# A change to a kernel

A Trainium2 kernel in raw Bass. Each change is traced through the code before it is run; then its result is given, and at the end why.

## The inputs

From the reference program:

~~~python
D_MODEL = 1024
BATCH = 1
SEQ = 256
DEPTH = 2
EPS = 1e-6
ATT_HEAD_DIM = 64
ATT_WIDTH = D_MODEL // 2
ATT_HEADS = ATT_WIDTH // ATT_HEAD_DIM
Q_BLOCK = 128
POOL_WIDTH = D_MODEL // 4
POOL_WINDOWS = (2, 4, 8, 16)
POOL_GROUPS = len(POOL_WINDOWS)
POOL_GROUP_DIM = POOL_WIDTH // POOL_GROUPS
SSM_WIDTH = D_MODEL - ATT_WIDTH - POOL_WIDTH
SSM_GROUP_CH = 16
SSM_GROUPS = SSM_WIDTH // SSM_GROUP_CH
SSM_STATE = 64
IN_COLS = 3 * ATT_WIDTH + ATT_HEADS + POOL_WIDTH + SSM_WIDTH
IN_SPLITS = (ATT_WIDTH, 2 * ATT_WIDTH, 3 * ATT_WIDTH, 3 * ATT_WIDTH + ATT_HEADS,
             3 * ATT_WIDTH + ATT_HEADS + POOL_WIDTH)
PEER_HEADS = 8
PEER_KEYS = 128
PEER_EXPERTS = PEER_KEYS * PEER_KEYS
PEER_QDIM = 256
PEER_HALF = PEER_QDIM // 2
PEER_TOPK = 16
PEER_CHUNK = 128
kernel_name = 'hybrid_fox_pool_s5_peer'
_drawn_inputs = setup_inputs
def setup_inputs(seed: int = 0) -> dict:
    key = jax.random.key(seed)
    ks = jax.random.split(key, 26)
    L, D = DEPTH, D_MODEL
    f32 = jnp.float32
    def nrm(k, shape, scale):
        return jax.random.normal(k, shape, f32) * scale
    def gain(k, shape):
        return 1.0 + 0.05 * jax.random.normal(k, shape, f32)
    n_idx = jnp.arange(SSM_STATE, dtype=f32)
    return {
        'x': nrm(ks[0], (BATCH, SEQ, D), 1.0),
        'norm1_g': gain(ks[1], (L, D)),
        'w_in': nrm(ks[2], (L, D, IN_COLS), D ** -0.5),
        'f_bias': jax.random.uniform(ks[3], (L, ATT_HEADS), f32, 1.0, 5.0),
        'q_gain': gain(ks[4], (L, ATT_HEAD_DIM)),
        'k_gain': gain(ks[5], (L, ATT_HEAD_DIM)),
        'pool_w': nrm(ks[6], (L, POOL_GROUPS, POOL_GROUP_DIM, POOL_GROUP_DIM), POOL_GROUP_DIM ** -0.5),
        'pool_scale': gain(ks[7], (L, POOL_WIDTH)),
        'ssm_a_re': -0.5 + 0.01 * jax.random.normal(ks[8], (L, SSM_GROUPS, SSM_STATE), f32),
        'ssm_a_im': math.pi * n_idx + 0.01 * jax.random.normal(ks[9], (L, SSM_GROUPS, SSM_STATE), f32),
        'ssm_log_dt': jax.random.uniform(ks[10], (L, SSM_GROUPS), f32, math.log(1e-3), math.log(1e-1)),
        'ssm_b_re': nrm(ks[11], (L, SSM_GROUPS, SSM_STATE, SSM_GROUP_CH), (2 * SSM_GROUP_CH) ** -0.5),
        'ssm_b_im': nrm(ks[12], (L, SSM_GROUPS, SSM_STATE, SSM_GROUP_CH), (2 * SSM_GROUP_CH) ** -0.5),
        'ssm_c_re': nrm(ks[13], (L, SSM_GROUPS, SSM_GROUP_CH, SSM_STATE), 0.5),
        'ssm_c_im': nrm(ks[14], (L, SSM_GROUPS, SSM_GROUP_CH, SSM_STATE), 0.5),
        'ssm_d': gain(ks[15], (L, SSM_WIDTH)),
        'glu_w': nrm(ks[16], (L, SSM_WIDTH, SSM_WIDTH), SSM_WIDTH ** -0.5),
        'glu_b': nrm(ks[17], (L, SSM_WIDTH), 0.01),
        'out_norm_g': gain(ks[18], (L, D)),
        'w_out': nrm(ks[19], (L, D, D), D ** -0.5),
        'norm2_g': gain(ks[20], (L, D)),
        'peer_wq': nrm(ks[21], (L, D, PEER_HEADS * PEER_QDIM), D ** -0.5),
        'peer_keys': nrm(ks[22], (L, PEER_HEADS, 2, PEER_KEYS, PEER_HALF), PEER_HALF ** -0.5),
        'peer_u': nrm(ks[23], (L, PEER_EXPERTS, D), D ** -0.5),
        'peer_v': nrm(ks[24], (L, PEER_EXPERTS, D), PEER_HEADS ** -0.5),
    }
def setup_inputs(seed=0):
    import zlib
    import numpy as np
    out = dict(_drawn_inputs(seed))
    spreads = {}
    factors = {'ssm_a_re': 6.416, 'glu_b': 5.617}
    for name, (base, spread) in spreads.items():
        noise = np.random.default_rng([zlib.crc32(name.encode()), seed]).standard_normal(out[name].shape)
        drawn = base * np.exp(spread * noise) if base else spread * noise
        out[name] = __import__('jax').numpy.asarray(drawn.astype(out[name].dtype))
    for name, factor in factors.items():
        out[name] = (out[name] * factor).astype(out[name].dtype)
    return out
~~~

## The kernel

This version passes the check below. Parts that the changes do not touch are left out, as marked.

~~~python
from contextlib import ExitStack
import numpy as np
import concourse.bass as bass
from concourse import mybir
F32 = mybir.dt.float32
U32 = mybir.dt.uint32
ALU = mybir.AluOpType
ACT = mybir.ActivationFunctionType
AX = mybir.AxisListType
P = 128
D = 1024
KD = D // P
SEQ = 256
TILES = SEQ // P
# ... lines 15 to 17 left out
HEADS, DH = 8, 64
PAIRS = HEADS // 2
WINDOWS = (2, 4, 8, 16)
GROUPS, STATE, GCH = 16, 64, 16
SB = GROUPS * STATE // P
# ... lines 23 to 25 left out
PICKS = PH * TOPK
SLOTS = 12
GRP = 4
QUADS = PICKS // GRP
# ... lines 30 to 36 stand in the diff
for _name, _w in (("ident", P), ("mask", P), ("ones", P), ("band", 4 * P), ("prev", 64), ("first", 64),
                  ("iota", TOPK), ("minus", HEADS), ("eps", 1)):
    CONST[_name] = (_at, _at + _w)
    _at += _w
# ... lines 41 to 43 left out
for _name, _w in (("g1", 8), ("qg", 1), ("kg", 1), ("pscale", 2), ("dskip", 2), ("glub", 2), ("og", 8),
                  ("fbias", 1), ("wf", KD * HEADS), ("gluw", 512), ("poolw", 256), ("cre", SB * BCH),
                  ("cim", SB * BCH), ("g2", D)):
# ... lines 47 to 51 left out
for _name, _w in (("are", SB), ("aim", SB), ("ldt", SB), ("bre", SB * BCH), ("bim", SB * BCH)):
    TAB[_name] = (_at, _at + _w)
    _at += _w
TAB_W = _at
CHUNKS = 20
CH_SSM, CH_POOL, CH_Q, CH_K, CH_V, CH_OUT, CH_ROUTE = 0, 1, 2, 4, 6, 8, 12
CHUNK_W = KD * 256 + 256
MIX = (("normA",), ("normT",), ("u",), ("pf",), ("bu",), ("qkv0", "scan"), ("qkv1", "backA"),
# ... lines 60 to 75 stand in the diff
    order = [("mix", s, 0) if type(s) is str else ("mix",) + s for s in MIX0]
    for n in range(STEPS):
        if n == 0:
            rows = [(0, r) for r in ROUTES] + [(1, r) for r in MIX1]
        else:
            rows = [(n + 1, r) for r in MIX + ROUTES] if n + 1 < STEPS else []
        at = 0
        for quad in range(QUADS):
            order.append(("open", n, quad))
            if quad == 0 and n:
# ... lines 86 to 92 stand in the diff
ORDER = script()
def in_slot(n, i):
    return (n == 0 and i < CH_ROUTE) or (n == 1 and i < CH_OUT)
def chunk_order():
    first = {"u": CH_SSM, "pf": CH_POOL, "qkv": CH_Q, "out": CH_OUT, "route": CH_ROUTE}
    order = []
    for kind, a, b in ORDER:
        name = a.rstrip("0123456789") if kind == "mix" else ""
        if name in first:
            order.append((b, first[name] + int(a[len(name):] or 0)))
# ... lines 103 to 123 left out
def trunk(nc, x, consts, small, tabs, weights, experts, out):
    ctx = ExitStack()
    with ctx:
# ... lines 127 to 133 left out
        ring = sb("ring", [P, 2, CHUNK_W])
# ... lines 135 to 138 left out
        W = [sb(f"work{i}", [P, D]) for i in range(4)]
        rot = sb("rot", [P, 2, SB, P])
        carry = sb("carry", [P, 2, SB])
        base = sb("base", [P, 24, SB])
        bT = sb("bT", [P, 2, 2, P])
# ... lines 144 to 146 left out
        uT = sb("uT", [P, TILES, 2, P])
        sT = sb("sT", [P, 2, P])
        hT1 = h2[:, 1, :].rearrange("p (a b) -> p a b", a=KD)
        gl = W[2][:, 0:768].rearrange("p (a b c) -> p a b c", a=3, b=2)
        up = sb("up", [P, TILES, 256])
        qTz = sb("qTz", [P, TILES, PAIRS, 2, P])
        kT = sb("kT", [P, PAIRS, SEQ])
        V = sb("V", [P, TILES, HEADS * DH])
        cT = sb("cT", [P, SEQ])
        def fg_(n):
            where = slot[0:HEADS, 0, :] if n == 1 else W[2][0:HEADS, :]
# ... lines 158 to 163 stand in the diff
            return (1, PB[:, 0, :], PB[:, 3, :]) if n == 1 else (0, PB[:, 3, :], PX[:, 1, :])
        prob = W[2][:, 0:512].rearrange("p (a b) -> p a b", a=2)
        probT = W[2][:, 512:1024].rearrange("p (a b) -> p a b", a=2)
        att_s = sb("att_s", [P, 3, HEADS])
# ... lines 168 to 170 left out
        qTs = W[2][:, 0:512].rearrange("p (a b) -> p a b", a=2)
        sc = W[2][:, 512:1024].rearrange("p (a b) -> p a b", a=2)
# ... lines 173 to 183 left out
        gate = sb("gate", [P, 2, PICKS])
        ge = sb("ge", [P, 7, 2, GRP])
        diag = sb("diag", [P, DIAGS, P])
        acc = ctx.enter_context(nc.psum_tensor("acc", [P, 2, 512], F32))
# ... lines 188 to 194 stand in the diff
                 "qkrms_ready", "qkn_ready", "qkT_psum", "qkT_ready", "v_ready", "logits_psum", "nmax_ready",
                 "exp_ready", "prob_ready", "probT_psum", "probT_ready", "pv_psum", "attT_ready",
                 "pool_psum", "pool_ready", "mix_psum", "mixT_ready", "sq_ready", "norm_psum", "norm_rms",
                 "merged_ready", "x1_ready", "sumsq_x1", "rms_x1", "h2_ready", "h2T_psum",
# ... lines 199 to 201 left out
        S = {name: sem(name) for name in names}
# ... lines 203 to 207 left out
        def s_(name, rows=P):
            a, b = SMALL[name]
            return sml[0:rows, a:b]
        def t_(name):
            a, b = TAB[name]
            return tabp[:, a:b]
        def b_bar_(l):
            return W[0] if l else W[1]
        ident, ones, eps = c_("ident"), c_("ones"), c_("eps")
        def run(pieces, opened, closed):
            for kind, a, b in ORDER:
                if kind == "open":
                    opened(a, b)
                elif kind == "close":
                    closed(a, b)
                elif a in pieces:
# ... lines 224 to 229 stand in the diff
            sp.dma_start(cst[:, :], consts).then_inc(S["cst_in"], 16)
            sp.dma_start(xs[:, 0, :], x[0]).then_inc(S["x_in0"], 16)
            sp.dma_start(tabp[:, :], tabs[0]).then_inc(S["tab_in"], 16)
            sp.dma_start(sml[:, :], small[0]).then_inc(S["small_in0"], 16)
            for i in range(CH_ROUTE):
                sp.dma_start(slot[:, i, :], weights[0, i, :, 0:KD * 256]).then_inc(chunk_in[i], 16)
                if i == 1:
                    sp.dma_start(xs[:, 1, :], x[1]).then_inc(S["x_in1"], 16)
# ... lines 238 to 247 stand in the diff
                sp.dma_start(ring[:, c % 2, 0:w], weights[n // TILES, i, :, 0:w]).then_inc(S[f"ring_in{c % 2}"], 16)
            for n in range(2, STEPS):
                for half in range(2):
                    cols = slice(half * 512, half * 512 + 512)
                    sp.wait_ge(S["drained"], 2 * n + half + 1)
                    sp.dma_start(out[n - 2, :, cols], xs[:, n % 2, cols]).then_inc(S["out_written"], 16)
            sp.wait_ge(S["out_written"], 64)
        @block.gpsimd
        def _(pool):
            chain = [0]
            def link(ins):
                chain[0] += 1
                ins.then_inc(S["pool_chain"], 1)
                pool.wait_ge(S["pool_chain"], chain[0])
            def lag(ins):
                chain[0] += 1
                ins.then_inc(S["pool_chain"], 1)
                if chain[0] > 1:
                    pool.wait_ge(S["pool_chain"], chain[0] - 1)
            def tt(o, a, b, op):
                return pool.tensor_tensor(o, a, b, op)
            def scaled(o, a, number, b, op):
                t = base[:, 16:18, :] if len(a.shape) == 3 else base[:, 3, :]
                link(pool.tensor_scalar(t, a, number, None, op))
                link(tt(o, t, b, ALU.mult))
            pool.memset(qTz[:, :, :, :, :], 0.0)
            pool.memset(cT[:, :], 0.0).then_inc(S["zeroed"], 1)
            def gather(n, quad):
                if quad % 4 == 0:
                    pool.wait_ge(S["routed"], PH * n + quad // 4 + 1)
                for e in range(GRP * quad, GRP * quad + GRP):
                    E = PICKS * n + e
                    if E < SLOTS:
                        pool.wait_ge(S["chunk_used"], max(uses(0, E), uses(1, E) if in_slot(1, E) else 0))
                        pool.wait_ge(S["qkT_ready"], 2)
# ... lines 283 to 289 left out
                        in_offset=bass.IndirectOffsetOnAxis(ap=idx[:, n % 2, e:e + 1], axis=0),
                    ).then_inc(landed[E % SLOTS], 16)
            b = lambda i: base[:, i, :]
            are, aim = t_("are"), t_("aim")
# ... lines 294 to 332 stand in the diff
                    lag(tt(uim, uim, t0, ALU.mult))
# ... lines 334 to 339 stand in the diff
                link(tt(b(13), b(13), Pi, ALU.add))
                link(tt(b(12), b(12), Pr, ALU.add))
                link(tt(b(16), b(12), are, ALU.mult))
                link(tt(b(17), b(13), aim, ALU.mult))
                link(tt(b(18), b(13), are, ALU.mult))
                link(tt(b(19), b(12), aim, ALU.mult))
                link(tt(b(16), b(16), b(17), ALU.add))
                link(tt(b(18), b(18), b(19), ALU.subtract))
                pool.wait_ge(S["inverse_ready"], l + 1)
                link(tt(b(16), b(16), b(23), ALU.mult))
                link(tt(b(17), b(18), b(23), ALU.mult))
                link(pool.tensor_scalar(b(20), R, 1.0, None, ALU.add))
            def b_bar(l):
                if l:
                    pool.wait_ge(S["rms_x1"], TILES)
                else:
                    pool.wait_ge(S["qkss_ready"], 1)
                cre = b(16).rearrange("p (j f) -> p f j", f=2).unsqueeze(3).to_broadcast([P, 2, 4, BCH])
                cim = b(17).rearrange("p (j f) -> p f j", f=2).unsqueeze(3).to_broadcast([P, 2, 4, BCH])
                v4 = lambda a: a.rearrange("p (f j c) -> p f j c", f=2, j=4)
                q = [b_bar_(l)[:, i * 256:i * 256 + 256] for i in range(4)]
                link(tt(v4(q[0]), v4(t_("bre")), cre, ALU.mult))
                link(tt(v4(q[1]), v4(t_("bim")), cim, ALU.mult))
                link(tt(v4(q[2]), v4(t_("bre")), cim, ALU.mult))
# ... lines 364 to 404 stand in the diff
            chain = [0]
            def link(ins):
                chain[0] += 1
                ins.then_inc(S["act_chain"], 1)
                act.wait_ge(S["act_chain"], chain[0])
            counts = {}
            def told(ins, name):
                counts[name] = counts.get(name, 0) + 1
                ins.then_inc(S[name], 1)
                act.wait_ge(S[name], counts[name])
            act.wait_ge(S["cst_in"], 16)
            def rms(n, ready, count, col, sumsq, done):
                act.wait_ge(S[ready], count)
                told(act.activation(W[1][:, :], xs[:, n % 2, :], ACT.Square, scale=D ** -0.5,
# ... lines 419 to 421 left out
            def normA(n):
                if n == TILES:
                    act.wait_ge(S["rot_ready"], 2)
                if n < TILES:
# ... lines 426 to 431 stand in the diff
                link(act.activation(fg[:, 1, :], fg[:, 0, :], ACT.Abs))
# ... lines 433 to 443 stand in the diff
            def glu(n):
                act.wait_ge(S["glu_psum"], n + 1)
                for hf in range(2):
                    ins = act.activation(gl[:, 1, hf, :], PX[:, 0, 256 + hf * P:256 + hf * P + P], ACT.Tanh,
                                         scale=0.25, bias=hglub[:, hf:hf + 1])
                told(ins, "sig_ready")
            def qkn(n):
# ... lines 451 to 458 left out
            def qkT(n):
                act.wait_ge(S["chunk_used"], uses(n, CH_V + 1))
                told(act.copy(V[:, n % 2, :], PB[:, qk_banks(n)[0] + 2, :]), "v_ready")
            def evict(n, h):
                H = HEADS * n + h
                w = P * (n % 2 + 1)
                act.wait_ge(S["probT_psum"], H + 1)
                if H >= 2:
                    act.wait_ge(S["pv_psum"], H - 1)
                told(act.copy(probT[:, h % 2, 0:w], PB[:, h % 2, 0:w]), "probT_ready")
            def att(n, i):
                w = P * (n % 2 + 1)
                for h in (2 * i - 2, 2 * i - 1):
                    if h >= 0:
                        evict(n, h)
                for h in (2 * i, 2 * i + 1):
                    if h < HEADS:
                        H = HEADS * n + h
# ... lines 477 to 479 left out
                        told(act.activation(prob[:, h % 2, 0:w], PX[:, h % 2, 0:w], ACT.Exp,
                                            bias=att_s[:, 0, h:h + 1], accum_out=att_s[:, 1, h:h + 1]), "exp_ready")
            def pool_(n):
                act.wait_ge(S["pool_psum"], n + 1)
                told(act.copy(h2[:, n % 2, 512:768], PB[:, 3, 0:256]), "pool_ready")
            def sq(n):
                act.wait_ge(S["attT_ready"], n + 1)
                link(act.activation(W[1][:, 0:512], h2[:, n % 2, 0:512], ACT.Square, scale=(HEADS * DH) ** -0.5))
                act.wait_ge(S["mixT_ready"], n + 1)
# ... lines 489 to 492 left out
            def merge(n):
# ... lines 494 to 498 left out
            def h2T(n):
# ... lines 500 to 503 left out
            def rp(n, h=0):
# ... lines 505 to 520 left out
            def weigh(n, quad):
                G = QUADS * n + quad
# ... lines 523 to 525 left out
                act.wait_ge(S["w_ready"], G + 1)
                for i in range(GRP - ((n, quad) in BY_VECTOR)):
                    d = by_tensor(GRP * G + i)
                    if d >= DIAGS:
# ... lines 530 to 536 stand in the diff
            chain = [0]
            def link(ins):
                chain[0] += 1
                ins.then_inc(S["dve_chain"], 1)
                dve.wait_ge(S["dve_chain"], chain[0])
            counts = {}
            def told(ins, name):
                counts[name] = counts.get(name, 0) + 1
                ins.then_inc(S[name], 1)
                dve.wait_ge(S[name], counts[name])
            def tt(o, a, b, op):
                return dve.tensor_tensor(o, a, b, op)
            def lag(ins):
                chain[0] += 1
                ins.then_inc(S["dve_chain"], 1)
                if chain[0] > 1:
                    dve.wait_ge(S["dve_chain"], chain[0] - 1)
            def inverse(n):
                dve.wait_ge(S["tab_in"], 16 * (n // TILES + 1))
                lag(tt(base[:, 22, :], t_("are"), t_("are"), ALU.mult))
# ... lines 557 to 562 stand in the diff
                if n == TILES:
                    dve.wait_ge(S["bT_psum"], 2)
                dve.wait_ge(S["rms_x"], n + 1)
                link(dve.reciprocal(st[:, 4:5], st[:, 1:2]))
                told(dve.tensor_scalar(W[0][:, :], xs[:, n % 2, :], st[:, 4:5], None, ALU.mult), "xn_ready")
            def normT(n):
                if n % TILES == 0:
                    dve.wait_ge(S[f"small_in{n // TILES}"], 16)
                for half in range(2):
                    dve.wait_ge(S["xT_psum"], 2 * n + half + 1)
                    g = s_("g1")[:, 4 * half:4 * half + 4].unsqueeze(2).to_broadcast([P, 4, P])
                    told(tt(hT_(n)[:, 4 * half:4 * half + 4, :], PX[:, half, :].rearrange("p (a b) -> p a b", a=4), g,
                       ALU.mult), "hT_ready")
            def u(n):
                if n % TILES == 0:
                    link(dve.tensor_scalar(ncim[:, :], s_("cim"), -1.0, None, ALU.mult))
# ... lines 579 to 590 stand in the diff
                dve.wait_ge(S["ln_ready"], n + 1)
                link(dve.scalar_tensor_tensor(fg[:, 4, :], fg[:, 0, :], 0.0, fg[:, 3, :], ALU.min, ALU.subtract))
                told(dve.tensor_tensor_scan(cT[0:HEADS, t * P:t * P + P], ones[0:HEADS, :], fg[:, 4, :],
                                            cT[0:HEADS, P - 1:P] if t else 0.0, ALU.mult, ALU.add), "c_ready")
            w3 = [w[:, :].rearrange("p (a b) -> p a b", a=SB) for w in W]
            cos_, sin_ = rot[:, 0, :, :], rot[:, 1, :, :]
            def bu(n):
# ... lines 598 to 609 stand in the diff
                        part = W[r][:, b * P:b * P + P]
                        ins = dve.tensor_tensor_scan(part, base[:, 20, b:b + 1].to_broadcast([P, P]), part,
# ... lines 612 to 620 stand in the diff
                link(tt(w3[1], w3[1], w3[0], ALU.add))
                link(dve.tensor_copy(carry[:, 0, :], w3[3][:, :, P - 1]))
                told(dve.tensor_copy(carry[:, 1, :], w3[1][:, :, P - 1]), "states_ready")
            def y_(n):
                dve.wait_ge(S["y_psum"], n + 1)
                y = gl[:, 2, :, :]
                for hf in range(2):
                    ins = dve.scalar_tensor_tensor(gl[:, 2, hf, :], uT[:, n % 2, hf, :], s_("dskip")[:, hf:hf + 1],
                                                   PX[:, 0, hf * P:hf * P + P], ALU.mult, ALU.add)
# ... lines 630 to 636 left out
            def glu(n):
# ... lines 638 to 640 left out
            def qkn(n):
# ... lines 642 to 650 left out
            def qkT(n):
# ... lines 652 to 658 left out
            def norm_prob(n, h):
                w = P * (n % 2 + 1)
                dve.wait_ge(S["exp_ready"], HEADS * n + h + 1)
# ... lines 662 to 664 left out
            def att(n, i):
                w = P * (n % 2 + 1)
                heads = [h for h in (2 * i, 2 * i + 1) if h < HEADS]
                for h in heads:
                    dve.wait_ge(S["logits_psum"], HEADS * n + h + 1)
# ... lines 670 to 673 left out
                if not heads:
                    dve.wait_ge(S["pv_psum"], HEADS * (n + 1))
                    told(dve.tensor_copy(h2[:, n % 2, 0:512], PB[:, 2, :]), "attT_ready")
            def mixp(n):
# ... lines 678 to 683 left out
            def merge(n):
# ... lines 685 to 692 left out
            def x1_(n):
                dve.wait_ge(S["chunk_used"], uses(n, CH_OUT + 3))
                x1 = xs[:, n % 2, :]
# ... lines 696 to 700 left out
            def top16(pairs, after=None):
                step = lag if len(pairs) == 2 else link
# ... lines 703 to 748 left out
            def drain(n):
# ... lines 750 to 752 left out
                for half in range(2):
                    x_half = xs[:, n % 2, half * 512:half * 512 + 512]
                    told(tt(x_half, x_half, acc[:, half, :], ALU.add), "drained")
            def ge_(i, G):
                return ge[:, i, G % 2, :]
            def dots(n, quad):
                G = QUADS * n + quad
                d, sq, arg, dg = (ge_(i, G) for i in range(4))
# ... lines 761 to 770 left out
            def weigh(n, quad):
                G = QUADS * n + quad
# ... lines 773 to 776 left out
                told(dve.scalar_tensor_tensor(w, ge_(4, G), 1.0, ge_(3, G), ALU.add, ALU.mult), "w_ready")
                if (n, quad) in BY_VECTOR:
                    E = GRP * G + GRP - 1
                    if by_vector(E):
# ... lines 781 to 787 stand in the diff
        def _(pe):
            def chunk(n, i):
                if in_slot(n, i):
# ... lines 791 to 794 left out
                return ring[:, c % 2, :]
# ... lines 796 to 799 left out
            def normT(n):
                if n == 0:
                    pe.wait_ge(S["cst_in"], 16)
                if n == 1:
                    pe.wait_ge(S["up_ready"], 1)
                    pe.wait_ge(S["fx_ready"], 1)
                pe.wait_ge(S["xn_ready"], n + 1)
                for k in range(KD):
                    ins = pe.transpose(PX[:, k // 4, (k % 4) * P:(k % 4) * P + P], W[0][:, k * P:k * P + P], ident)
                    if k % 4 == 3:
# ... lines 810 to 843 stand in the diff
                pe.wait_ge(S["uT_ready"], n + 1)
                pe.wait_ge(S["bT_ready"], n // TILES + 1)
# ... lines 846 to 852 stand in the diff
                            rows = slice(BCH * j, BCH * j + BCH)
                            ins = pe.matmul(PB[:, j, (2 * hf + r) * P:(2 * hf + r + 1) * P], bT[rows, hf, r, :],
# ... lines 855 to 862 stand in the diff
                    ins = pe.matmul(PB[:, bank, (i % 2) * 256:(i % 2) * 256 + 256], hT_(n)[:, k, :], c[:, k, :],
                                    start=(k == 0), stop=(k == KD - 1))
                used(ins)
            def y_(n):
                pe.wait_ge(S["states_ready"], n + 1)
                xr, xi = (W[i][:, :].rearrange("p (j f t) -> p j f t", j=4, f=2) for i in (3, 1))
                for hf in range(2):
                    for j in range(4):
                        b = 4 * hf + j
# ... lines 872 to 875 left out
            def glu(n):
# ... lines 877 to 883 left out
            def qkT(n):
                pe.wait_ge(S["qkn_ready"], n + 1)
                pe.wait_ge(S["up_ready"], n + 1)
                pe.wait_ge(S["fx_ready"], n + 1)
                if n == 1:
                    pe.wait_ge(S["v_ready"], 2)
# ... lines 890 to 894 left out
            def logits(n, h):
# ... lines 896 to 898 left out
                if h == 0:
                    pe.wait_ge(S["qkT_ready"], n + 1)
# ... lines 901 to 905 left out
                one = ident[:, h:h + 1]
                pe.matmul(o, qTz[:, t, h // 2, h % 2, :], kT[:, h // 2, 0:w], start=True, stop=False)
                pe.matmul(o, c_("minus")[:, h:h + 1].to_broadcast([P, P]), cT[:, 0:w], start=False, stop=False)
                pe.matmul(o, cT[:, t * P:t * P + P], one.to_broadcast([P, w]), start=False, stop=False)
                pe.matmul(PX[:, h % 2, t * P:t * P + P], ident, c_("mask"), start=False,
# ... lines 911 to 916 stand in the diff
                for b in range(n % TILES + 1):
                    ins = pe.transpose(PB[:, h % 2, b * P:b * P + P], prob[:, h % 2, b * P:b * P + P], ident)
                ins.then_inc(S["probT_psum"], 1)
            def pv(n, h):
                H = HEADS * n + h
                t = n % TILES
                if h == 0:
                    pe.wait_ge(S["v_ready"], n + 1)
                pe.wait_ge(S["probT_ready"], H + 1)
                o = PB[DH * (h % 2):DH * (h % 2) + DH, 2, (h // 2) * P:(h // 2) * P + P]
                for b in range(t + 1):
                    ins = pe.matmul(o, V[:, b, h * DH:(h + 1) * DH], probT[:, h % 2, b * P:b * P + P],
                                    start=(b == 0), stop=(b == t))
                ins.then_inc(S["pv_psum"], 1)
            def att(n, i):
# ... lines 932 to 934 left out
                for h in (2 * i, 2 * i + 1):
                    if h < HEADS:
                        logits(n, h)
                for h in before:
                    pv(n, h)
            def pool_(n):
# ... lines 941 to 946 stand in the diff
                    o = PB[64 * (g % 2):64 * (g % 2) + 64, 3, (g // 2) * P:(g // 2) * P + P]
                    pe.matmul(o, up[:, t, g * 64:g * 64 + 64], band[:, g, :], start=True, stop=False)
                    ins = pe.matmul(o[:, 0:16], up[:, 0, g * 64:g * 64 + 64], edge[:, g, :], start=False, stop=True)
                ins.then_inc(S["pool_psum"], 1)
            def mixp(n):
                pe.wait_ge(S["pool_ready"], n + 1)
                for pr in range(2):
                    ins = pe.matmul(PB[:, 3, 256 + pr * P:256 + pr * P + P], s_("poolw")[:, pr * P:pr * P + P],
                                    h2[:, n % 2, 512 + pr * P:512 + pr * P + P], start=True, stop=True)
                ins.then_inc(S["mix_psum"], 1)
            def merge(n):
# ... lines 958 to 973 left out
            def h2T(n):
                pe.wait_ge(S["h2_ready"], n + 1)
                if n == 0:
                    pe.wait_ge(S["qkT_ready"], 2)
# ... lines 978 to 981 left out
            def rp(n, h=0):
# ... lines 983 to 1024 left out
            run(dict(normT=normT, u=u, pf=pf, bT=turn_b, bu=bu, qkv=qkv, y=y_, glu=glu, qkT=qkT, att=att, pool=pool_,
                     mixp=mixp, merge=merge, out=out_, h2T=h2T, rp=rp, route=route), lambda n, quad: None, close)
# ... lines 1027 to 1048 left out
def small_pack(i):
    L = DEPTH
    o = np.zeros((L, P, SMALL_W), np.float32)
    tab = np.zeros((L, P, TAB_W), np.float32)
# ... lines 1053 to 1059 left out
    def block_diagonal(a, inner):
        _, b, g, r, c = a.shape
# ... lines 1062 to 1086 left out
def weight_pack(i):
    L = DEPTH
# ... lines 1089 to 1123 left out
~~~

## The check

Each version is built for the chip and then run in the instruction-level simulator with its race detector on. The run must end, and the outputs must be finite and agree with the reference within bounds. A version can fail by a data race, a semaphore race, a deadlock, NaN or inf, wrong values, a read of memory that it has not written, or a refusal by the build. The simulator fills memory that was never written with NaN and refuses most reads of bytes that still belong to an earlier tile. The race detector takes semaphore waits and drains, with what follows from them, as order. Queue order serves between TensorE's matmuls and transposes, except in the row-tile case below; on another engine it does not order a compute instruction's write after an earlier compute instruction's read, whatever the distance. It also counts as data races, when nothing orders them, two engines on one PSUM bank and 32-partition quadrant, reads included; two matmuls from different row tiles of one tiling mode into one bank and quadrant; and two Pool instructions in which different Q7 cores both read or both write the same 16 partitions, the cores being counted from each operand's start partition. A wait on an engine's compute instruction covers its earlier compute instructions. Most reads of SBUF or PSUM bytes last written under another tensor's name are refused, padding included.

## Change 1, to the kernel above

~~~diff
--- before.py
+++ after.py
@@ -30,7 +30,8 @@
 DIAGS = 6
 NEG = -1.0e30
 REPLACED = -3.0e38
-HALVINGS = 14
+HALVINGS = 9
+TERMS = 5
 GELU_C, GELU_S = 0.044715, 0.7978845608028654
 CONST = {}
 _at = 0
@@ -60,16 +61,16 @@
        ("qkv2", "backB"), ("y", "qkv3"), ("glu", "qkv4", "qkn"), ("qkv5",), ("qkT",),
        ("att0", "pool"), ("att1", "mixp"), ("att2",), ("att3",), ("att4", "sq"), ("merge",), ("out0",), ("out1",),
        ("out2",), ("out3", "x1"), ("h2T", "rp"), ("route0",))
-MIX0 = ("inverse", "tab0", "tab1", "tab2", "tab3", "tab4", "tab5", "tab6", "tab7", "tab8",
-        "normA", "normT", "u", "pf", ("normA", 1), "qkv0", "qkv1", ("normT", 1), "qkv2", "qkv3", "qkn", "qkv4",
-        "qkv5", "qkT", "att0", "pool", "att1", "mixp", "att2", "att3", "bT", "att4", "bu", ("u", 1), "scan",
-        ("pf", 1), "backA", ("qkv0", 1), ("qkv1", 1), "backB", "y", ("qkv2", 1), "glu", "sq", ("qkv3", 1),
-        "merge", ("qkn", 1), ("qkv4", 1), ("qkv5", 1), "out0", "out1", ("qkT", 1), "out2", "out3", "x1",
-        "h2T", "rp", "route0")
-MIX1 = (("bu",), ("scan",), ("backA",), ("backB",), ("y",), ("glu", "pool", "inverse"), ("att0",),
+MIX0 = ("dt", "inverse", "tab0", "tab1", "tab2", "tab3", "tab4",
+        "normA", "normT", "u", "pf", ("normA", 1), "qkv0", "qkv1", ("normT", 1), "rotate", "qkv2", "qkv3",
+        "qkn", "qkv4", "qkv5", "bT", "qkT", "bu", "att0", ("u", 1), "scan", "att1", ("pf", 1),
+        "backA", "att2", "pool", "backB", "att3", "mixp", "att4", ("qkv0", 1), "y", ("qkv1", 1), ("qkv2", 1),
+        "glu", ("qkv3", 1), "sq", "merge", ("qkn", 1), ("qkv4", 1), ("qkv5", 1), "out0", "out1", ("qkT", 1),
+        "out2", "out3", "x1", "h2T", "rp", "route0")
+MIX1 = (("bu",), ("scan",), ("backA",), ("backB",), ("y",), ("glu", "pool", "dt", "inverse"), ("att0",),
         ("att1", "mixp"), ("att2", "tab0"), ("att3", "tab1"), ("att4", "sq", "tab2"), ("merge", "tab3"),
-        ("out0", "tab4"), ("out1",), ("out2",), ("out3", "x1"), ("h2T", "rp"), ("route0",), ("route1",),
-        ("route2", "tab5"), ("route3", "tab6"), ("route4", "tab7"), ("route5", "tab8"), ("route6", "bT"),
+        ("out0",), ("out1",), ("out2",), ("out3", "x1"), ("h2T", "rp"), ("route0",), ("route1",),
+        ("route2", "tab4"), ("route3", "tab5"), ("route4", "tab6"), ("route5", "tab7"), ("route6", "bT"),
         ("route7",))
 ROUTES = tuple((f"route{h}",) for h in range(1, PH))
 def script():
@@ -86,7 +87,7 @@
                 order.append(("mix", "drain", n - 1))
             while at < len(rows) * (quad + 1) // QUADS:
                 step, row = rows[at]
-                order += [("mix", s, 2 if s[:3] == "tab" or s in ("inverse", "bT") else step) for s in row]
+                order += [("mix", s, 2 if s[:3] == "tab" or s in ("dt", "inverse", "bT") else step) for s in row]
                 at += 1
             order.append(("close", n, quad))
     return order + [("mix", "drain", STEPS - 1)]
@@ -158,6 +159,14 @@
             return where[:, 0:5 * P].rearrange("p (a b) -> p a b", a=5)
         def qk_(n):
             return (slot[:, 1, 0:D], slot[:, 1, D:2 * D]) if n == 1 else (W[1][:, :], W[0][:, :])
+        def turning(n):
+            return ring[:, 1, 0:D] if n == 0 else W[2][:, :]
+        def u_at(n):
+            return PB[:, 3, 0:256] if n == 1 else PX[:, 0, 0:256]
+        def p_at(n):
+            return PB[:, 3, 0:256] if n == 1 else PX[:, 1, 0:256]
+        def f_at(n):
+            return PB[0:HEADS, 3, 256:384] if n == 1 else PX[0:HEADS, 1, 256:384]
         def hT_(n):
             return hT1 if n == 1 else hT
         def qk_banks(n):
@@ -188,7 +197,7 @@
         PX = ctx.enter_context(nc.psum_tensor("PX", [P, 2, 512], F32))
         PB = ctx.enter_context(nc.psum_tensor("PB", [P, 4, 512], F32))
         names = ["cst_in", "x_in0", "x_in1", "small_in0", "small_in1", "ring_in0", "ring_in1", "chunk_used",
-                 "zeroed", "tab_in", "inverse_ready", "rot_ready", "sumsq_x", "rms_x", "xn_ready", "xT_psum", "hT_ready", "pf_psum",
+                 "zeroed", "tab_in", "inverse_ready", "dt_ready", "doubled", "rot_ready", "sumsq_x", "rms_x", "xn_ready", "xT_psum", "hT_ready", "pf_psum",
                  "uT_ready", "fx_ready", "up_ready", "ln_ready", "c_ready", "bbar_ready", "bT_psum", "bT_ready",
                  "bu_psum", "rot_in_done", "states_ready", "y_psum", "garg_ready", "gtanh_ready", "z_ready",
                  "glu_psum", "sig_ready", "s_ready", "qksq_ready", "qkss_ready",
@@ -224,6 +233,22 @@
                     pieces[a](b)
                 elif a.rstrip("0123456789") in pieces:
                     pieces[a.rstrip("0123456789")](b, int(a.lstrip("abcdefghijklmnopqrstuvwxyz")))
+        def rotate(tt, lag, link, scratch, sizes):
+            for m in sizes:
+                if m == 1:
+                    lag(tt(rot[:, 0, :, 0], base[:, 9, :], ones[:, 0:SB], ALU.add))
+                    link(tt(rot[:, 1, :, 0], base[:, 11, :], ones[:, 0:SB], ALU.mult))
+                er = rot[:, 0, :, m - 1:m].to_broadcast([P, SB, m])
+                ei = rot[:, 1, :, m - 1:m].to_broadcast([P, SB, m])
+                lo = [rot[:, r, :, 0:m] for r in range(2)]
+                hi = [rot[:, r, :, m:2 * m] for r in range(2)]
+                t = [scratch[:, i * 512:i * 512 + SB * m].rearrange("p (a b) -> p a b", a=SB) for i in range(2)]
+                lag(tt(t[0], lo[1], ei, ALU.mult))
+                lag(tt(t[1], lo[1], er, ALU.mult))
+                lag(tt(hi[0], lo[0], er, ALU.mult))
+                lag(tt(hi[1], lo[0], ei, ALU.mult))
+                lag(tt(hi[0], hi[0], t[0], ALU.subtract))
+                link(tt(hi[1], hi[1], t[1], ALU.add))
         block = ctx.enter_context(nc.Block())
         @block.sync
         def _(sp):
@@ -238,10 +263,13 @@
             for c, (n, i) in enumerate(RING):
                 if n == 1 and RING[c - 1][0] == 0:
                     sp.wait_ge(S["rot_ready"], 1)
+                    sp.wait_ge(S["bT_ready"], 1)
                     sp.dma_start(tabp[:, :], tabs[1]).then_inc(S["tab_in"], 16)
                 if n == 2 and RING[c - 1][0] == 1:
                     sp.wait_ge(S["routed"], 2 * PH)
                     sp.dma_start(sml[:, :], small[1]).then_inc(S["small_in1"], 16)
+                if c == 1:
+                    sp.wait_ge(S["states_ready"], 1)
                 if c >= 2:
                     sp.wait_ge(S["chunk_used"], uses(*RING[c - 2]))
                 w = CHUNK_W if i >= CH_ROUTE else KD * 256
@@ -294,39 +322,31 @@
             re, im = base[:, 4:6, :], base[:, 6:8, :]
             ure, uim, t0, t1 = base[:, 8:10, :], base[:, 10:12, :], base[:, 12:14, :], base[:, 14:16, :]
             R, Pr, Pi = b(8), b(9), b(11)
-            def exp_dt(l):
+            def exp_start(l):
                 pool.wait_ge(S["tab_in"], 16 * (l + 1))
                 if l:
                     pool.wait_ge(S["states_ready"], TILES)
-                link(pool.tensor_scalar(b(1), t_("ldt"), 0.5 ** HALVINGS, None, ALU.mult))
-                link(pool.tensor_scalar(b(2), b(1), 1 / 3, 1.0, ALU.mult, ALU.add))
-                scaled(b(2), b(2), 0.5, b(1), ALU.mult)
-                scaled(b(0), b(2), 1.0, b(1), ALU.add)
-                for _ in range(HALVINGS):
-                    scaled(b(0), b(0), 2.0, b(0), ALU.add)
-            def exp_start(l):
-                link(pool.memset(b(5), 0.0))
-                link(pool.memset(b(6), 0.0))
-                scaled(b(4), b(0), 1.0, are, ALU.add)
-                scaled(b(7), b(0), 1.0, aim, ALU.add)
+                lag(pool.memset(b(5), 0.0))
+                lag(pool.memset(b(6), 0.0))
+                pool.wait_ge(S["dt_ready"], l + 1)
+                lag(tt(b(4), b(0), are, ALU.mult))
+                link(tt(b(7), b(0), aim, ALU.mult))
                 link(pool.tensor_scalar(base[:, 4:8, :], base[:, 4:8, :], 0.5 ** HALVINGS, None, ALU.mult))
-                link(pool.tensor_scalar(ure, re, 1 / 3, 1.0, ALU.mult, ALU.add))
-                link(pool.tensor_scalar(uim, im, 1 / 3, None, ALU.mult))
-                for last in range(2):
-                    link(tt(t0, re, ure, ALU.mult))
-                    link(tt(t1, im, uim, ALU.mult))
-                    link(tt(t0, t0, t1, ALU.subtract))
-                    link(tt(t1, re, uim, ALU.mult))
-                    link(tt(uim, im, ure, ALU.mult))
-                    link(tt(uim, uim, t1, ALU.add))
-                    if last:
-                        link(pool.tensor_copy(ure, t0))
-                    else:
-                        link(pool.tensor_scalar(ure, t0, 0.5, 1.0, ALU.mult, ALU.add))
-                        link(pool.tensor_scalar(uim, uim, 0.5, None, ALU.mult))
-            def exp_double(l):
+                lag(pool.tensor_scalar(ure, re, 1 / TERMS, 1.0, ALU.mult, ALU.add))
+                link(pool.tensor_scalar(uim, im, 1 / TERMS, None, ALU.mult))
+                t2, t3 = base[:, 16:18, :], base[:, 18:20, :]
+                for k in range(TERMS - 1, 0, -1):
+                    lag(tt(t0, re, ure, ALU.mult))
+                    lag(tt(t1, im, uim, ALU.mult))
+                    lag(tt(t2, re, uim, ALU.mult))
+                    lag(tt(t3, im, ure, ALU.mult))
+                    lag(tt(t0, t0, t1, ALU.subtract))
+                    lag(tt(t2, t2, t3, ALU.add))
+                    lag(pool.tensor_scalar(ure, t0, 1 / k, 1.0 if k > 1 else 0.0, ALU.mult, ALU.add))
+                    link(pool.tensor_scalar(uim, t2, 1 / k, None, ALU.mult))
+            def exp_double(l, times):
                 t2 = base[:, 16:18, :]
-                for _ in range(HALVINGS // 2):
+                for _ in range(times):
                     lag(tt(t1, uim, uim, ALU.mult))
                     lag(pool.tensor_scalar(t0, ure, 2.0, 2.0, ALU.mult, ALU.add))
                     lag(pool.tensor_scalar(t2, ure, 2.0, None, ALU.add))
@@ -334,6 +354,7 @@
                     link(tt(ure, ure, t2, ALU.mult))
                     link(tt(ure, ure, t1, ALU.subtract))
             def coefficients(l):
+                pool.tensor_copy(b(10), b(8)).then_inc(S["doubled"], 1)
                 link(tt(b(12), R, Pr, ALU.mult))
                 link(tt(b(13), R, Pi, ALU.mult))
                 link(tt(b(12), b(12), R, ALU.add))
@@ -364,41 +385,23 @@
                 link(tt(v4(q[3]), v4(t_("bim")), cre, ALU.mult))
                 link(tt(q[0], q[0], q[1], ALU.subtract))
                 tt(q[2], q[2], q[3], ALU.add).then_inc(S["bbar_ready"], 1)
-            def rotate(l, sizes):
-                if sizes[0] == 1:
-                    link(pool.tensor_scalar(rot[:, 0, :, 0:1], Pr.unsqueeze(2), 1.0, None, ALU.add))
-                    link(pool.tensor_copy(rot[:, 1, :, 0:1], Pi.unsqueeze(2)))
-                scratch = W[1] if l else W[3]
-                for m in sizes:
-                    er = rot[:, 0, :, m - 1:m].to_broadcast([P, SB, m])
-                    ei = rot[:, 1, :, m - 1:m].to_broadcast([P, SB, m])
-                    lo = [rot[:, r, :, 0:m] for r in range(2)]
-                    hi = [rot[:, r, :, m:2 * m] for r in range(2)]
-                    t = [scratch[:, i * 512:i * 512 + SB * m].rearrange("p (a b) -> p a b", a=SB) for i in range(2)]
-                    lag(tt(t[0], lo[1], ei, ALU.mult))
-                    lag(tt(t[1], lo[1], er, ALU.mult))
-                    lag(tt(hi[0], lo[0], er, ALU.mult))
-                    lag(tt(hi[1], lo[0], ei, ALU.mult))
-                    lag(tt(hi[0], hi[0], t[0], ALU.subtract))
-                    ins = tt(hi[1], hi[1], t[1], ALU.add)
-                    if m == P // 2:
-                        ins.then_inc(S["rot_ready"], 1)
-                    else:
-                        link(ins)
             def tab(n, part):
                 l = n // TILES
                 if part == 0:
-                    exp_dt(l)
+                    exp_start(l)
                 elif part == 1:
-                    exp_start(l)
-                elif part in (2, 3):
-                    exp_double(l)
+                    exp_double(l, HALVINGS // 2)
+                elif part == 2:
+                    exp_double(l, HALVINGS - HALVINGS // 2)
+                elif part == 3:
+                    coefficients(l)
                 elif part == 4:
-                    coefficients(l)
-                elif part == 5:
                     b_bar(l)
-                else:
-                    rotate(l, ((1, 2, 4, 8, 16), (32,), (64,))[part - 6])
+                elif part in (5, 6, 7):
+                    if l:
+                        rotate(tt, lag, link, W[1], ((1, 2, 4, 8, 16), (32,), (64,))[part - 5])
+                    if part == 7 and l:
+                        pool.tensor_copy(base[:, 21, :], Pr).then_inc(S["rot_ready"], 1)
             run(dict(tab=tab), gather, lambda n, quad: None)
         @block.scalar
         def _(act):
@@ -426,6 +429,12 @@
                     rms(n, f"x_in{n}", 16, 0, "sumsq_x", "rms_x")
                 else:
                     rms(n, "drained", 2 * (n - 1), 0, "sumsq_x", "rms_x")
+            def dt(n):
+                l = n // TILES
+                act.wait_ge(S["tab_in"], 16 * (l + 1))
+                if l:
+                    act.wait_ge(S["bT_ready"], 1)
+                told(act.activation(base[:, 0, :], t_("ldt"), ACT.Exp), "dt_ready")
             def pf(n):
                 act.wait_ge(S["fx_ready"], n + 1)
                 fg = fg_(n)
@@ -433,11 +442,11 @@
                 link(act.activation(fg[:, 2, :], fg[:, 1, :], ACT.Exp, scale=-1.0))
                 told(act.activation(fg[:, 3, :], fg[:, 2, :], ACT.Ln, bias=ones[0:HEADS, 0:1]), "ln_ready")
                 act.wait_ge(S["pf_psum"], n + 1)
-                told(act.copy(up[:, n % 2, :], PX[:, 1, 0:256]), "up_ready")
+                told(act.copy(up[:, n % 2, :], p_at(n)), "up_ready")
             def turn_b(n):
                 l = n // TILES
                 act.wait_ge(S["bT_psum"], l + 1)
-                told(act.copy(bT[:, :, :, :].rearrange("p a b c -> p (a b c)"), PB[:, 0 if n else 3, :]), "bT_ready")
+                told(act.copy(bT[:, :, :, :].rearrange("p a b c -> p (a b c)"), PB[:, 0, :]), "bT_ready")
             def y(n):
                 act.wait_ge(S["garg_ready"], n + 1)
                 told(act.activation(gl[:, 1, :, :], gl[:, 0, :, :], ACT.Tanh, scale=GELU_S), "gtanh_ready")
@@ -530,7 +539,7 @@
                         act.wait_ge(S["expert_done"], d - DIAGS + 1)
                     act.activation(diag[:, d % DIAGS, :], ident, ACT.Copy,
                                    scale=ge[:, 5, G % 2, i:i + 1]).then_inc(S["diag_ready"], 1)
-            run(dict(normA=normA, pf=pf, bT=turn_b, y=y, glu=glu, qkn=qkn, qkT=qkT, att=att, pool=pool_, sq=sq,
+            run(dict(dt=dt, normA=normA, pf=pf, bT=turn_b, y=y, glu=glu, qkn=qkn, qkT=qkT, att=att, pool=pool_, sq=sq,
                      merge=merge, x1=x1_, h2T=h2T, rp=rp, route=route), lambda n, quad: None, weigh)
         @block.vector
         def _(dve):
@@ -557,6 +566,10 @@
                 link(tt(base[:, 23, :], t_("aim"), t_("aim"), ALU.mult))
                 link(tt(base[:, 23, :], base[:, 22, :], base[:, 23, :], ALU.add))
                 told(dve.reciprocal(base[:, 23, :], base[:, 23, :]), "inverse_ready")
+            def rotate_(n):
+                dve.wait_ge(S["doubled"], 1)
+                rotate(tt, lag, link, W[3], (1, 2, 4, 8, 16, 32, 64))
+                told(dve.tensor_copy(base[:, 21, :], base[:, 9, :]), "rot_ready")
             def normA(n):
                 if n < TILES:
                     dve.wait_ge(S[f"x_in{n}"], 16)
@@ -579,12 +592,12 @@
                     link(dve.tensor_scalar(ogq[:, :], s_("og")[:, 6:8], 0.25, None, ALU.mult))
                     link(dve.tensor_scalar(hglub[:, :], s_("glub"), 0.5, None, ALU.mult))
                 dve.wait_ge(S["chunk_used"], uses(n, CH_SSM))
-                told(dve.tensor_copy(uT[:, n % 2, :, :].rearrange("p a b -> p (a b)"), PX[:, 0, 0:256]), "uT_ready")
+                told(dve.tensor_copy(uT[:, n % 2, :, :].rearrange("p a b -> p (a b)"), u_at(n)), "uT_ready")
             def pf(n):
                 t = n % TILES
                 dve.wait_ge(S["pf_psum"], n + 1)
                 fg = fg_(n)
-                told(dve.tensor_scalar(fg[:, 0, :], PX[0:HEADS, 1, 256:384], s_("fbias", HEADS), None,
+                told(dve.tensor_scalar(fg[:, 0, :], f_at(n), s_("fbias", HEADS), None,
                                   ALU.add), "fx_ready")
                 if n == 0:
                     dve.wait_ge(S["zeroed"], 1)
@@ -598,12 +611,14 @@
                 dve.wait_ge(S["rot_ready"], n // TILES + 1)
                 dve.wait_ge(S["bu_psum"], n + 1)
                 drive = PB[:, :, :].rearrange("p j (f r t) -> p r (j f) t", f=2, r=2)
+                spare = turning(n).rearrange("p (a b) -> p a b", a=SB)
                 link(tt(w3[0], drive[:, 0], cos_, ALU.mult))
-                link(tt(w3[2], drive[:, 1], sin_, ALU.mult))
+                link(tt(spare, drive[:, 1], sin_, ALU.mult))
                 link(tt(w3[1], drive[:, 1], cos_, ALU.mult))
                 told(tt(w3[3], drive[:, 0], sin_, ALU.mult), "rot_in_done")
             def scan(n):
-                link(tt(w3[0], w3[0], w3[2], ALU.add))
+                spare = turning(n).rearrange("p (a b) -> p a b", a=SB)
+                link(tt(w3[0], w3[0], spare, ALU.add))
                 link(tt(w3[1], w3[1], w3[3], ALU.subtract))
                 for r in range(2):
                     for b in range(SB):
@@ -612,9 +627,10 @@
                                                      carry[:, r, b:b + 1] if n % TILES else 0.0, ALU.mult, ALU.add)
                 link(ins)
             def back(n):
+                spare = turning(n).rearrange("p (a b) -> p a b", a=SB)
                 link(tt(w3[3], w3[0], cos_, ALU.mult))
-                link(tt(w3[2], w3[1], sin_, ALU.mult))
-                link(tt(w3[3], w3[3], w3[2], ALU.subtract))
+                link(tt(spare, w3[1], sin_, ALU.mult))
+                link(tt(w3[3], w3[3], spare, ALU.subtract))
             def back_im(n):
                 link(tt(w3[1], w3[1], cos_, ALU.mult))
                 link(tt(w3[0], w3[0], sin_, ALU.mult))
@@ -781,7 +797,7 @@
                         dve.wait_ge(S["added"], by_vector(E))
                     dve.scalar_tensor_tensor(xs[:, n % 2, :], slot[:, E % SLOTS, D:2 * D], w[:, GRP - 1:GRP],
                                              xs[:, n % 2, :], ALU.mult, ALU.add).then_inc(S["added"], 1)
-            run(dict(inverse=inverse, normA=normA, normT=normT, u=u, pf=pf, bu=bu, scan=scan, backA=back, backB=back_im, y=y_,
+            run(dict(inverse=inverse, rotate=rotate_, normA=normA, normT=normT, u=u, pf=pf, bu=bu, scan=scan, backA=back, backB=back_im, y=y_,
                      glu=glu, qkn=qkn, qkT=qkT, att=att, mixp=mixp, merge=merge, x1=x1_, route=route,
                      drain=drain), dots, weigh)
         @block.tensor
@@ -810,34 +826,37 @@
                         ins.then_inc(S["xT_psum"], 1)
             def u(n):
                 pe.wait_ge(S["hT_ready"], 2 * n + 2)
+                if n == 1:
+                    pe.wait_ge(S["rot_in_done"], 1)
                 c = by_k(chunk(n, CH_SSM))
                 for hf in range(2):
                     for k in range(KD):
-                        ins = pe.matmul(PX[:, 0, hf * P:hf * P + P], c[:, k, hf * P:hf * P + P], hT_(n)[:, k, :],
+                        ins = pe.matmul(u_at(n)[:, hf * P:hf * P + P], c[:, k, hf * P:hf * P + P], hT_(n)[:, k, :],
                                         start=(k == 0), stop=(k == KD - 1))
                 used(ins)
             def pf(n):
                 if n % TILES == 0:
                     pe.wait_ge(S[f"small_in{n // TILES}"], 16)
+                if n == 1:
+                    pe.wait_ge(S["uT_ready"], 2)
                 c = by_k(chunk(n, CH_POOL))
                 for k in range(KD):
-                    ins = pe.matmul(PX[:, 1, 0:256], hT_(n)[:, k, :], c[:, k, :], start=(k == 0), stop=(k == KD - 1))
+                    ins = pe.matmul(p_at(n), hT_(n)[:, k, :], c[:, k, :], start=(k == 0), stop=(k == KD - 1))
                 used(ins)
                 wf = s_("wf").rearrange("p (k c) -> p k c", k=KD)
                 for k in range(KD):
-                    ins = pe.matmul(PX[0:HEADS, 1, 256:384], wf[:, k, :], hT_(n)[:, k, :], start=(k == 0), stop=(k == KD - 1))
+                    ins = pe.matmul(f_at(n), wf[:, k, :], hT_(n)[:, k, :], start=(k == 0), stop=(k == KD - 1))
                 ins.then_inc(S["pf_psum"], 1)
             def turn_b(n):
                 pe.wait_ge(S["bbar_ready"], n // TILES + 1)
                 if n:
                     pe.wait_ge(S["h2T_ready"], 2 * n)
                 else:
-                    pe.wait_ge(S["mixT_ready"], 1)
-                bank = 0 if n else 3
+                    pe.wait_ge(S["qkn_ready"], 1)
                 for hf in range(2):
                     for r in range(2):
                         i = 2 * hf + r
-                        ins = pe.transpose(PB[:, bank, i * P:i * P + P],
+                        ins = pe.transpose(PB[:, 0, i * P:i * P + P],
                                            b_bar_(n // TILES)[:, 512 * r + hf * P:512 * r + hf * P + P], ident)
                 ins.then_inc(S["bT_psum"], 1)
             def bu(n):
@@ -846,7 +865,8 @@
                 if n:
                     pe.wait_ge(S["sc_ready"], PH * n)
                 else:
-                    pe.wait_ge(S["attT_ready"], 1)
+                    pe.wait_ge(S["v_ready"], 1)
+                    pe.wait_ge(S["qkT_ready"], 1)
                 for hf in range(2):
                     for r in range(2):
                         for j in range(4):
@@ -855,8 +875,10 @@
                                             uT[rows, n % 2, hf, :], start=True, stop=True)
                 ins.then_inc(S["bu_psum"], 1)
             def qkv(n, i):
-                if n and i == 0:
-                    pe.wait_ge(S["rot_in_done"], 1 if n == 1 else n + 1)
+                if n >= 2 and i == 0:
+                    pe.wait_ge(S["rot_in_done"], n + 1)
+                if n == 1 and i % 2 == 0:
+                    pe.wait_ge(S[("probT_ready", "attT_ready", "mixT_ready")[i // 2]], HEADS if i == 0 else 1)
                 bank = qk_banks(n)[0] + i // 2
                 c = by_k(chunk(n, CH_Q + i))
                 for k in range(KD):
@@ -911,6 +933,8 @@
                           stop=True).then_inc(S["logits_psum"], 1)
             def turn(n, h):
                 H = HEADS * n + h
+                if h == 0:
+                    pe.wait_ge(S["rot_in_done"], n + 1)
                 pe.wait_ge(S["prob_ready"], H + 1)
                 if h >= 2:
                     pe.wait_ge(S["probT_ready"], H - 1)
@@ -941,6 +965,11 @@
                 t = n % TILES
                 pe.wait_ge(S["up_ready"], n + 1)
                 pe.wait_ge(S["qkT_ready"], n + 1)
+                if n == 0:
+                    pe.wait_ge(S["up_ready"], 2)
+                    pe.wait_ge(S["fx_ready"], 2)
+                else:
+                    pe.wait_ge(S["rot_in_done"], n + 1)
                 band = c_("band").rearrange("p (g t) -> p g t", g=4)
                 edge = c_("prev" if t else "first").rearrange("p (g t) -> p g t", g=4)
                 for g in range(4):
~~~

### Trace

1. Hunks in order.
- Constants: `HALVINGS` 14 to 9, new `TERMS = 5`.
- Scripts: MIX0 and MIX1 reordered, with new pieces `dt` and `rotate`; tab parts run 0 to 7. `dt` joins the step-2 pieces.
- Helpers: `turning`, `u_at`, `p_at`, `f_at`. Tile 0's scratch becomes `ring[:, 1, 0:D]`; tile 1's u and pf results move to PB bank 3.
- Semaphores: `dt_ready` and `doubled`.
- `rotate` becomes a shared function.
- SP: `bT_ready` added before the second tabs load, and `states_ready` before ring chunk 1.
- Pool: exponential rewritten, a `doubled` marker added, layer 0 rotation removed.
- ACT: `dt`, `p_at`, and bT always from PB bank 0.
- DVE: `rotate_`, `u_at`, `f_at`, and `spare` in bu, scan and back.
- PE: waits moved in u, pf, turn_b, bu, qkv, turn and pool_.

2. Exponential values. With TERMS 5 the loop runs k = 4, 3, 2, 1. It starts from 1 + z/5; k = 4 gives 1 + z·u/4, and k = 1 adds 0.0, leaving e^z − 1 through z^5. The largest |z| is near 63π·0.1/512, about 0.039, so the lost term is near 5e-12. Doublings are 9 // 2 = 4 and 9 − 4 = 5, nine in all, matching `0.5 ** HALVINGS`. The operands are b4 = dt·are, b7 = dt·aim, b5 = b6 = 0. `base[:, 0, :]` now holds dt itself, so dropping the "+1" form is right. The values agree.

3. Ordering under `lag`, which waits for the instruction before its own. `t0 -= t1` is issued after the lag on t3, so t2, t1 and t0 are complete. `t2 += t3` follows the lag that completed t3. The `ure` write follows completion of `t0 -= t1`, and of t3's read of `ure`. `uim` reads t2 after the next lag completed it, then links. Base 16:20 is free then, since coefficients writes it later. This holds.

4. `rotate`, m = 1: `lag` writes rot real column 0, `link` writes imaginary column 0, and both are complete before er and ei are read. In the body, `hi[0] - t[0]` is issued after the lag on hi[1] has completed hi[0]. The final `link` closes the round, and m = 2 reads column 1 afterwards. At m = 64 the scratch spans 512 + 8·64 = 1024, which fits W[3]. Does DVE see Pr and Pi? It waits for `doubled`, attached to a copy issued after the linked doublings. The copy overwrites b(10), which no printed line reads before exp_start rewrites it. Nothing in coefficients writes b(9) or b(11).

5. Is `ones` loaded for DVE and Pool? ACT waits for `cst_in` before any piece, then raises `dt_ready`. Pool waits for `dt_ready`, and DVE for `doubled`. Both are therefore ordered after the load.

6. `rot_ready` now comes from DVE first and Pool second. Could Pool's increment meet a wait for 1? Pool in layer 1 has passed `pool.wait_ge(S["states_ready"], TILES)`, which follows DVE's own increment and its wait. No semaphore race follows. The old `rot_ready` also ordered `base[:, 20, :]` for scan; is that lost? PE's turn_b waits for `bbar_ready`, raised after coefficients, and DVE's bu waits for `bu_psum`. The order survives.

7. Second tabs load. The readers of tabs[0] are DVE inverse, ACT dt, and Pool through b_bar. `bT_ready` ≥ 1 follows `bbar_ready`, after `inverse_ready` and `dt_ready`, so all readers are finished. Deadlock in ACT dt(2)? It needs `tab_in` 32. RING[0..7] are the route chunks of tile 0 and RING[8] is tile 1's out0; to reach c = 8, SP needs route5 of tile 0 used. That precedes dt in MIX1, which stands after seven route rows and five MIX1 rows. No cycle.

8. Ring scratch. bu(0) writes `ring[:, 1, 0:D]` before scan and back read it, all on DVE with links. The only DMA into slot 1 early on is c = 1, which waits for `states_ready` 1, after the last read. Chunk 0 uses slot 0, so route0 is not held. D = 1024 lies inside CHUNK_W = 2304.

9. bT(0) in PB bank 0. qk_banks(0) starts at bank 0, so q is there; `qkn_ready` 1 follows the normalisation, whose body is left out. Its input W[1] is made by b_bar after `qkss_ready`. W[1] is next written by DVE bu, behind `bu_psum`, and by sq, later still. bu(0) on PE takes all four banks: bank 0 behind `bT_ready`, bank 1 behind `qkn_ready`, bank 2 behind `v_ready`, bank 3 behind `qkT_ready`.

10. Attention beside the scan. att0 writes logits to PX only. turn, h = 0, waits for `rot_in_done` 1 before it writes PB 0 and 1, so banks 0 to 2 are free of DVE. Do prob and probT in W[2] meet the scan? Tile 0's spare is the ring, so W[2] is left alone. y writes gl in W[2] after DVE's att4, which waited for `pv_psum` 8.

11. Bank 3. u(1) waits for `rot_in_done` 1. pf(1) waits for `uT_ready` 2 before reusing columns 0:256. f_at lies at 256:384, and its start clears bits only after p's sum has ended. DVE reads f_at first; ACT copies p_at only after `fx_ready` 2, so the two readers do not collide. pool_(0) waits for `up_ready` 2 and `fx_ready` 2. For n = 1 it waits for `rot_in_done` 2.

12. qkv(1): i = 0 takes bank 1 behind `probT_ready` 8; i = 2 takes bank 2 behind `attT_ready` 1; i = 4 takes bank 3 behind `mixT_ready` 1. att4 and mixp stand earlier on PE, so each wait can be met.

13. Deadlock run over the middle of MIX0. PE: bu, att0, u1, att1, pf1, att2, pool, att3, mixp, att4. DVE: bu, att0, u1, scan, att1, pf1, backA, att2, backB, att3, mixp, att4. ACT: att0, att1, pf1, att2, pool, att3, att4. pf1 on PE needs `uT_ready` 2, which DVE gives before att1. pool needs ACT's and DVE's pf1, both ahead of att2 there. mixp needs ACT's pool, ahead of its att3. The orders agree. Logits' left-out waits cannot be read.

14. Layer 1. Pool's rot writes follow `states_ready` 2. W[1] as scratch follows b_bar's wait for `rms_x1` 2, and ACT normA(2) waits for `rot_ready` 2. dt(2) overwrites base 0 after `bT_ready` 1, past exp_start's reads. cT columns 128:256, written by pf(1), are disjoint from logits(0)'s columns 0:128.

15. Weighing. No fault was found. The riskiest new access is the ring scratch, closed by `sp.wait_ge(S["states_ready"], 1)`; next is bank 3, closed by pool_'s waits for `up_ready` 2 and `fx_ready` 2. What remains is the unseen bodies of qkn, merge and logits. The forecast is a pass.

Verdict before the run: it passes the check (chance of passing: 80 in 100).

### Result

The version passed the check.

## Why change 1 passed

A near version failed with a data race:

~~~text
PsumBankConflict: PSUM bank conflict (core 0): DVE READ(PX) and the earlier PE WRITE(PX) both use PSUM bank 2, partitions 0-31, and nothing orders them: the earlier instruction is PE instruction #148 and engine DVE is only synchronized with PE instructions through #128.
Prior Instruction I-10730 :  PE Matmult out=[dt.float32@PX_set+384:[[1024, 128], [1, 128]]] in=[dt.float32@h2_set+1920:[[2048, 128], [1, 128]], dt.float32@slot_set+1920:[[24576, 128], [1, 128]]] start_tensor_calc=False stop_tensor_calc=True tile_size=(128, 128) tile_position=(0, 0)  update:S[chunk_used]++1
[cut]
~~~

From that version to this one (the hunks that bear on the fault; 5 others are left out):

~~~diff
--- before.py
+++ after.py
@@ -163,9 +163,9 @@
             return ring[:, 1, 0:D] if n == 0 else W[2][:, :]
         def u_at(n):
-            return PX[:, 0, 256:512] if n == 1 else PX[:, 0, 0:256]
+            return PB[:, 3, 0:256] if n == 1 else PX[:, 0, 0:256]
         def p_at(n):
-            return PX[:, 1, 128:384] if n == 1 else PX[:, 1, 0:256]
+            return PB[:, 3, 0:256] if n == 1 else PX[:, 1, 0:256]
         def f_at(n):
-            return PX[0:HEADS, 1, 384:512] if n == 1 else PX[0:HEADS, 1, 256:384]
+            return PB[0:HEADS, 3, 256:384] if n == 1 else PX[0:HEADS, 1, 256:384]
         def hT_(n):
             return hT1 if n == 1 else hT
@@ -827,4 +827,6 @@
             def u(n):
                 pe.wait_ge(S["hT_ready"], 2 * n + 2)
+                if n == 1:
+                    pe.wait_ge(S["rot_in_done"], 1)
                 c = by_k(chunk(n, CH_SSM))
                 for hf in range(2):
@@ -836,4 +838,6 @@
                 if n % TILES == 0:
                     pe.wait_ge(S[f"small_in{n // TILES}"], 16)
+                if n == 1:
+                    pe.wait_ge(S["uT_ready"], 2)
                 c = by_k(chunk(n, CH_POOL))
                 for k in range(KD):
~~~

The place most open to a break is tile 1's u and pf results, computed while tile 0's attention runs. The rule is the check's: two engines on one PSUM bank and 32-partition quadrant, unordered, count as a race; the PSUM page gives it as a real collision.

The near version put them in PX, `PX[:, 0, 256:512]` and `PX[:, 1, 128:384]`, beside the logits that att writes to `PX[:, h % 2, ...]`. In its message PE I-10730 writes `PX_set+384`, 128 columns, with `update:S[chunk_used]++1`. That fits the last matmul of u(1), columns 384 to 511 of PX bank 0. The DVE read of PX is not named; likely it is the logits read of att0, whose wait covers PE only up to the logits.

Here `u_at`, `p_at` and `f_at` send tile 1 to PB bank 3, away from the logits. `pe.wait_ge(S["rot_in_done"], 1)` holds u(1) until DVE has read the bu drive there. `pe.wait_ge(S["uT_ready"], 2)` holds pf(1) until DVE has copied u. pool_(0) waits for `up_ready` 2 and `fx_ready` 2 before reusing the bank.

On a chip. No chip run of this version is shown, and a pass in the simulator leaves that open.

The trace in hindsight. The forecast was right. Steps 10 and 11 decided it: logits go to PX only, and bank 3 is closed by `rot_in_done`, `uT_ready`, `up_ready` and `fx_ready`. Step 15 ranked the ring scratch first and bank 3 second; the near version broke over tile 1's u result.

Step 13 says "DVE gives before att1"; the order it lists, and the true one, agree: u1, scan, att1.

Step 7 says dt "stands after seven route rows and five MIX1 rows"; ROUTES has 7 rows and dt is in the sixth MIX1 row, so the count holds.

Steps 9 and 13 rested on the left-out bodies of qkn and logits; step 7 also on the unprinted RING list. The pass settles those doubts for the check only.

To carry over. When a matmul result is moved so that it overlaps another phase, list every engine that touches its PSUM bank in that phase, not only its columns, and find the wait that orders each pair.
